# A change to a kernel

A Trainium2 kernel in raw Bass. Each change is traced through the code before it is run; then its result is given, and at the end why.

## The inputs

From the reference program:

~~~python
D_MODEL = 2048
BATCH = 1
SEQ = 256
DEPTH = 2
N_MIXERS = 4
DEEPNORM_ALPHA = (2.0 * DEPTH) ** 0.25
DEEPNORM_BETA = (8.0 * DEPTH) ** -0.25
LN_EPS = 1e-5
D_FF = 4 * D_MODEL
NEG_INF = -1e30
LRU_WIDTH = D_MODEL
LRU_BLOCKS = 8
LRU_BLOCK_W = LRU_WIDTH // LRU_BLOCKS
CONV_WIDTH = 4
LRU_C = 8.0
ATTN_HEAD_DIM = 128
ATTN_HEADS = D_MODEL // ATTN_HEAD_DIM
MOBA_BLOCK = 256
MOBA_TOPK = 3
MOBA_Q_CHUNK = 16
ROPE_THETA = 500000.0
ROPE_DIM = ATTN_HEAD_DIM // 4
RWKV_HEAD_DIM = 64
RWKV_HEADS = D_MODEL // RWKV_HEAD_DIM
RWKV_DECAY_LORA = 96
RWKV_AAA_LORA = 96
RWKV_GATE_LORA = 256
RWKV_LNX_EPS = 64e-5
POOL_WINDOWS = (2, 4, 8, 16)
POOL_GROUPS = len(POOL_WINDOWS)
POOL_GROUP_W = D_MODEL // POOL_GROUPS
kernel_name = "hybrid_rglru_moba_rwkv7_pool_deepnorm"
~~~

The reference program's inputs, by name, type and shape:

~~~text
x: float32 [1, 256, 2048]
ln_g: float32 [2, 2, 2048]
ln_b: float32 [2, 2, 2048]
mlp_w1: float32 [2, 2048, 8192]
mlp_w2: float32 [2, 8192, 2048]
rg_w_in: float32 [1, 2048, 4096]
rg_conv_w: float32 [1, 4, 2048]
rg_conv_b: float32 [1, 2048]
rg_gate_a_w: float32 [1, 8, 256, 256]
rg_gate_a_b: float32 [1, 8, 256]
rg_gate_x_w: float32 [1, 8, 256, 256]
rg_gate_x_b: float32 [1, 8, 256]
rg_lambda: float32 [1, 2048]
rg_w_out: float32 [1, 2048, 2048]
moba_w_qkv: float32 [1, 2048, 6144]
moba_w_out: float32 [1, 2048, 2048]
rwkv_mu: float32 [0, 6, 2048]
rwkv_w_rkv: float32 [0, 3, 2048, 2048]
rwkv_w0: float32 [0, 2048]
rwkv_w_w1: float32 [0, 2048, 96]
rwkv_w_w2: float32 [0, 96, 2048]
rwkv_a0: float32 [0, 2048]
rwkv_a_w1: float32 [0, 2048, 96]
rwkv_a_w2: float32 [0, 96, 2048]
rwkv_g_w1: float32 [0, 2048, 256]
rwkv_g_w2: float32 [0, 256, 2048]
rwkv_k_k: float32 [0, 2048]
rwkv_k_a: float32 [0, 2048]
rwkv_r_k: float32 [0, 32, 64]
rwkv_lnx_g: float32 [0, 2048]
rwkv_lnx_b: float32 [0, 2048]
rwkv_w_out: float32 [0, 2048, 2048]
pool_w: float32 [0, 4, 512, 512]
pool_scale: float32 [0, 2048]
~~~

## The kernel

This version passes the check below. Parts that the changes do not touch are left out, as marked.

~~~python
from contextlib import ExitStack
import numpy as np
import concourse.bass as bass
from concourse import mybir
F32 = mybir.dt.float32
F32R = mybir.dt.float32r
ALU = mybir.AluOpType
ACT = mybir.ActivationFunctionType
AX_X = mybir.AxisListType.X
P = 128
T = 256
D = 2048
NC = D // P
HALVES = T // P
GROUP = 4
NG = NC // GROUP
COLS = GROUP * P
KCH = 2
BLOCKS = NC // KCH
# ... lines 20 to 22 left out
AHEAD = 7
D_FF = 8192
SLABS = D_FF // D
# ... lines 26 to 29 left out
ROPE_HALF = 16
# ... lines 31 to 40 left out
B_QKV = B_MLP0 + 2 * SLABS * NG * BLOCKS
B_MO = B_QKV + 3 * NG * BLOCKS
# ... lines 43 to 47 left out
LATE = AHEAD + BLOCKS - 1
START = AHEAD + 2
NEXT = LATE + 3
# ... lines 51 to 54 left out
MOVES = 16 * GROUP * GROUP
PV_AT = BLOCKS + 1
W2_ORDER = [(t, kb) for lo, hi in ((0, HELD), (HELD, BLOCKS)) for t in range(2) for kb in range(lo, hi)]
W2_DONE = [W2_ORDER.index((t, BLOCKS - 1)) + 1 for t in range(2)]
C_LNG, C_LNB, C_CONVW, C_CONVB, C_BA, C_BX, C_LAM = 0, 64, 128, 192, 208, 224, 240
def build_trunk(nc, x, ln_g, ln_b, mlp_w1, mlp_w2, rg_w_in, rg_conv_w, rg_conv_b, rg_gate_a_w,
                rg_gate_a_b, rg_gate_x_w, rg_gate_x_b, rg_lambda, rg_w_out, moba_w_qkv, moba_w_out,
                rope, out):
    with ExitStack() as ctx:
        def sb(name, shape, dt=F32):
            return ctx.enter_context(nc.sbuf_tensor(name, shape, dt))
        def sem(name):
            return ctx.enter_context(nc.semaphore(name))
        xin = sb("xin", [P, NC, 2, T], F32R)
        hid = sb("hid", [P, NC, 2, T], F32R)
        gate = sb("gate", [P, NC * T])
        f1 = sb("f1", [P, NC * T])
        f2 = sb("f2", [P, NC * T])
        f3 = sb("f3", [P, NC * T])
        wst = sb("wst", [P, STAGE, BLK])
        wh = sb("wh", [P, SPLITS, BLK], F32R)
        wl = sb("wl", [P, SPLITS, BLK], F32R)
        prm = sb("prm", [P, 256])
        ident = sb("ident", [P, P])
# ... lines 79 to 85 stand in the diff
        tok = sb("tok", [P, 3, HALVES])
        stat = sb("stat", [P, 4, 8])
        ps = ctx.enter_context(nc.psum_tensor("ps", [P, 8, 512], F32))
        u3 = f1[:, :].rearrange("p (c t) -> p c t", t=T)
        r3 = f2[:, :].rearrange("p (c t) -> p c t", t=T)
        i3 = f3[:, :].rearrange("p (c t) -> p c t", t=T)
        acc = gate[:, :].rearrange("p (c t) -> p c t", t=T)
# ... lines 93 to 103 stand in the diff
        prob_out = f2[:, 1536:3072].rearrange("p (q n) -> p q n", q=GROUP)
        prob_quad = f2[:, 0:1536].rearrange("p (i n) -> p i n", i=GROUP)
        probt = f2[:, 1536:3072].rearrange("p (h n) -> p h n", n=3 * P)
        res = f1[:, :].rearrange("p (a n) -> p a n", a=HALVES)
        gain_row, bias_row = gate[:, 0:D], gate[:, D:2 * D]
        diag = f2[:, 0:4 * P].rearrange("p (h k n) -> p h k n", h=HALVES, k=2)
        norm_t = f3[:, :].rearrange("p (c t) -> p c t", t=T)
# ... lines 111 to 116 left out
        prm_loaded = sem("prm_loaded")
        wh_done = sem("wh_done")
        wl_done = sem("wl_done")
        mm_done = sem("mm_done")
# ... lines 121 to 159 left out
        ln_inv = sem("ln_inv")
        z_dve = sem("z_dve")
        z_pool = sem("z_pool")
        v_done = sem("v_done")
        x_hi = sem("x_hi")
        h0_ready = sem("h0_ready")
# ... lines 166 to 171 stand in the diff
        bias_ready = sem("bias_ready")
        exp_done = sem("exp_done")
        p_ready = sem("p_ready")
        v_stored = sem("v_stored")
        p_moved = sem("p_moved")
        pt_ready = sem("pt_ready")
# ... lines 178 to 181 left out
        q_ready = sem("q_ready")
        out_shift = sem("out_shift")
        diag_ready = sem("diag_ready")
        out_sum = sem("out_sum")
        out_act = sem("out_act")
        out_done = sem("out_done")
        stored = sem("stored")
        by_quad = nc.dram_tensor("sq_by_quad", (P, HALVES * COLS), F32, kind="Internal").ap()
        to_quad = by_quad.rearrange("(q t) (i n) -> i t q n", q=GROUP, i=GROUP)
        def part_moves(dst, src, of):
            return [(dst[q * 32:(q + 1) * 32, i, :], src[i * 32:(i + 1) * 32, q, :])
                    for i in of for q in range(GROUP)]
        def banks(half):
            return ps[:, 4 * half:4 * half + 4, :]
        def xt_bank(k):
            return ps[:, 4 + k % 4, :].rearrange("p (c t) -> p c t", t=T)
        def cols_of(w, first):
            return w.rearrange("(b k p) n -> b p k n", k=KCH, p=P)[:, :, :, bass.ds(first, COLS)]
        block = ctx.enter_context(nc.Block())
        @block.sync
        def _(sp):
            def load_block(src, kb, b):
                slot = kb % STAGE
                if b is not None:
                    sp.wait_ge(wl_done, b - (STAGE - 1))
                sp.dma_start(wst[:, slot, :].rearrange("p (k n) -> p k n", k=KCH), src)\
                  .then_inc(stage_full[slot], 16)
            def load_turn(w, col, b, also={}):
                col = sp.snap(col)
                src = cols_of(w, col)
                for kb in range(BLOCKS):
                    if kb in also:
                        also[kb]()
                    load_block(src[kb], kb, b + kb)
            w_in = rg_w_in[0]
            first = cols_of(w_in, D)
            x_src = x[0].rearrange("(a p) n -> p a n", p=P)
            for kb in range(BLOCKS):
                pair = slice(kb * KCH * P, (kb + 1) * KCH * P)
                sp.dma_start(res[:, :, pair], x_src[:, :, pair]).then_inc(x_loaded[kb], 16)
                if kb > 1:
                    load_block(first[kb], kb, None if kb < STAGE else kb)
            for dst, src in ((f2[0:64, 0:P], ln_g.rearrange("a b (c p) -> (a b c) p", p=P)),
                             (f2[64:128, 0:P], ln_b.rearrange("a b (c p) -> (a b c) p", p=P)),
                             (f2[0:64, P:2 * P], rg_conv_w.rearrange("l k (c p) -> (l k c) p", p=P)),
                             (f2[64:80, P:2 * P], rg_conv_b.rearrange("l (c p) -> (l c) p", p=P)),
# ... lines 228 to 234 stand in the diff
            for gb in range(BLOCKS):
                w = (rg_gate_a_w, rg_gate_x_w)[(gb // 2) % 2]
                n0 = (gb // 4) * 4 + (gb % 2) * 2
                sp.wait_ge(wl_done, B_GATES + gb - (STAGE - 1))
                sp.dma_start(wst[:, gb % STAGE, :].rearrange("p (k n) -> p k n", n=LRU_W),
                             w[0, n0:n0 + 2].rearrange("n (k p) v -> p (n k) v", p=P))\
                  .then_inc(stage_full[gb % STAGE], 16)
            with sp.Fori(0, NG) as t:
                load_turn(w_in, t * COLS, B_G + t * BLOCKS)
            load_turn(rg_w_out[0], 0, B_RO)
            sp.wait_ge(h_ready, NG)
            for g in range(NG):
                cols = slice(g * COLS, (g + 1) * COLS)
                sp.dma_start(res[:, :, cols], x_src[:, :, cols]).then_inc(x_again[g], 16)
            with sp.Fori(1, NG) as t:
                load_turn(rg_w_out[0], t * COLS, B_RO + t * BLOCKS)
            def load_rows(n):
                if n == 0:
                    sp.wait_ge(pair_ready, R_RO + BLOCKS)
                else:
                    sp.wait_ge(prepped, NG * (n + 1))
                for dst, src in ((gain_row, ln_g), (bias_row, ln_b)):
                    sp.dma_start(dst, src[n // 2, n % 2:n % 2 + 1, :].to_broadcast([P, D]))\
                      .then_inc(rows_loaded, 16)
            def load_mlp(layer, b0, sq0, free):
                w2 = mlp_w2[layer].rearrange("(s r) n -> s r n", r=D)
                def squares_out(s, t):
                    sp.wait_ge(psum_free, free + s * (2 * NG) + t + 1)
                    for i in range(GROUP):
                        sp.dma_start(to_quad[i], sqr[i * 32:(i + 1) * 32, :, :]).then_inc(sq_out, 16)
                def squares_back(s, t):
                    sp.wait_ge(sq_out, (sq0 + s * NG + t + 1) * (16 * GROUP))
                    sp.dma_start(quad, by_quad.rearrange("p (i n) -> p i n", i=GROUP)).then_inc(sq_back, 16)
                def load_w2(s, t, b):
                    slab = sp.snap(s + 0)
                    col = sp.snap(t * COLS)
                    for kb in range(BLOCKS):
                        src = w2[bass.ds(slab, 1), kb * KCH * P:(kb + 1) * KCH * P, bass.ds(col, COLS)]
                        load_block(src.rearrange("s (k p) n -> p (s k) n", p=P), kb, b + kb)
                def load_w2_pair(s, b, also):
                    slab = sp.snap(s + 0)
                    for n, (t, kb) in enumerate(W2_ORDER):
                        if n in also:
                            also[n]()
                        src = w2[bass.ds(slab, 1), kb * KCH * P:(kb + 1) * KCH * P, t * COLS:(t + 1) * COLS]
                        load_block(src.rearrange("s (k p) n -> p (s k) n", p=P), n, b + n)
                with sp.Fori(0, SLABS) as s:
                    def squares(t):
                        return {2: lambda: squares_out(s, t), 3: lambda: squares_back(s, t)}
                    with sp.Fori(0, 2) as t:
                        load_turn(mlp_w1[layer], s * D + t * COLS, b0 + s * SLAB_BLOCKS + t * BLOCKS)
                    for t in range(2, NG):
                        load_turn(mlp_w1[layer], s * D + t * COLS, b0 + s * SLAB_BLOCKS + t * BLOCKS, squares(t - 2))
                    bw = b0 + NG * BLOCKS + s * SLAB_BLOCKS
                    load_w2_pair(s, bw, {**squares(2), **{BLOCKS + n: f for n, f in squares(3).items()}})
                    with sp.Fori(2, NG) as t:
                        load_w2(s, t, bw + t * BLOCKS)
            load_rows(0)
# ... lines 293 to 298 stand in the diff
                    sp.dma_start(dst, src).then_inc(qk_moved, 16)
            def move_p(g):
                sp.wait_ge(p_ready, g + 1)
                for dst, src in part_moves(prob_quad, prob_out, (0, 1)):
                    sp.dma_start(dst, src).then_inc(p_moved, 16)
            for g in range(NG):
                k_before = {2: lambda: move_qk(g - 1, 1)} if g else {}
                p_before = {3: lambda: move_p(g - 1)} if g else {}
                for part, also in enumerate((k_before, p_before, {2: lambda: move_qk(g, 0)})):
                    load_turn(moba_w_qkv[0], part * D + g * COLS, B_QKV + (3 * g + part) * BLOCKS, also)
# ... lines 309 to 315 left out
            with sp.Fori(2, NG) as t:
                load_turn(moba_w_out[0], t * COLS, B_MO + t * BLOCKS)
            load_mlp(1, B_MLP1, SLABS * NG, T_MLP1)
            for h in range(HALVES):
                for g in range(1, NG):
                    sp.wait_ge(out_done, h * (NG - 1) + g)
                    cols = slice(g * COLS, (g + 1) * COLS)
                    sp.dma_start(out[0, h * P:(h + 1) * P, cols], res[:, h, cols]).then_inc(stored, 16)
            sp.wait_ge(stored, 16 * HALVES * NG)
        @block.gpsimd
        def _(pool):
# ... lines 327 to 332 left out
            for lo, base, n in ((0, 0, P), (P, P, 2 * P)):
                pool.affine_select(out=maskt[:, lo:lo + n], in_=maskt[:, lo:lo + n],
                                   compare_op=ALU.is_ge, fill=NEG, base=base,
                                   pattern=[[-1, n]], channel_multiplier=1).then_inc(consts, 1)
            for n in range(3):
                for g in (2, 3):
                    cols = slice(g * COLS, (g + 1) * COLS)
                    pool.wait_ge(ln_inv, 2 * n + 1)
                    pool.tensor_scalar(res[:, 0, cols], res[:, 0, cols], mv[:, 0, 0:1], rstd[:, 0:1],
                                       ALU.subtract, ALU.mult).then_inc(z_pool, 1)
        @block.tensor
        def _(pe):
            one_by_one = [(n, low) for n in range(GROUP) for low in range(2)]
            by_twos = [(n, low) for m in range(0, GROUP, 2) for low in range(2) for n in (m, m + 1)]
            def turn(src, half, b, ready, between={}, halved=False):
                dst = banks(half)
                for kb in range(BLOCKS):
# ... lines 350 to 356 left out
                    for c in range(kb * KCH, (kb + 1) * KCH):
# ... lines 358 to 360 left out
                        for n, low in (by_twos if kb == 0 else one_by_one):
                            w = slice(c % KCH * COLS + n * P, c % KCH * COLS + (n + 1) * P)
                            if low:
                                mm = pe.matmul(dst[:, n, 0:T], wl[:, s, w], src[:, c, 0, :],
                                               start=False, stop=(c == NC - 1))
                            else:
                                pe.matmul(dst[:, n, :], wh[:, s, w], src[:, c, :, :], start=(c == 0), stop=False)
                    mm.then_inc(mm_done, 1)
            def token_step(src, first, a, c, part, low, at=None):
                s = (c // KCH if at is None else at) % SPLITS
                w = slice(c % KCH * COLS, (c % KCH + 1) * COLS)
                dst = ps[:, first + a, :]
# ... lines 373 to 375 left out
            def token_turn(src, first, b, ready, between={}):
                for kb in range(BLOCKS):
# ... lines 378 to 385 left out
                    mm.then_inc(mm_done, 1)
            def last_token_turn(b, ready, n):
                for a in range(HALVES):
                    for kb in range(BLOCKS):
# ... lines 390 to 395 left out
                        if a == 1:
                            mm.then_inc(mm_done, 1)
# ... lines 398 to 415 left out
            def parameters():
                pe.wait_ge(prm_loaded, 16 * 8)
# ... lines 418 to 434 left out
            for gt in range(4):
                dst = banks(gt % 2)
# ... lines 437 to 440 left out
                for half in range(2):
                    gb = 2 * gt + half
                    pe.wait_ge(pair_ready, R_CONV + 4 * (gt // 2) + 2 * half + 2)
# ... lines 444 to 457 left out
                    mm.then_inc(mm_done, 1)
# ... lines 459 to 497 left out
            def begun_token_turn(n, b, ready):
                for kb in range(BLOCKS):
# ... lines 500 to 508 left out
                    mm.then_inc(mm_done, 1)
            def scores(g):
                S = banks(1)
                pe.wait_ge(qk_ready, 2 * g + 2)
# ... lines 513 to 518 left out
            def weighted(g):
                pe.wait_ge(pt_ready, g + 1)
# ... lines 521 to 527 left out
            def output_sums(free):
# ... lines 529 to 531 left out
                for h in range(HALVES):
                    pe.matmul(ps[:, h, :], ident[:, :], bias_row[:, 0:COLS], start=True, stop=False)
                for h in range(HALVES):
                    pe.wait_ge(diag_ready, 2 * h + 2)
                    pe.matmul(ps[:, h, :], diag[:, h, 0, :], res[:, h, 0:COLS], start=False, stop=False)
                    pe.matmul(ps[:, h, :], diag[:, h, 1, :], gain_row[:, 0:COLS], start=False, stop=True)\
# ... lines 538 to 547 left out
            def held_pair(src, b, ready, free, between={}):
                for n, (t, kb) in enumerate(W2_ORDER):
# ... lines 550 to 555 left out
                    for c in range(kb * KCH, (kb + 1) * KCH):
                        for part, low in ((0, 0), (1, 0), (0, 1)):
                            for a in range(HALVES):
                                mm = token_step(src, 4 * t, a, c, part, low, n)
                    mm.then_inc(mm_done, 1)
# ... lines 561 to 592 left out
            out_unit(B_RO, R_RO, T_RO, 0)
            mlp(B_MLP0, R_LN0, R_SQ0, T_MLP0, 1)
            for g in range(NG):
                b = B_QKV + 3 * g * BLOCKS
                own, other = 2 * (g % 2), 2 * (1 - g % 2)
                if g == 0:
# ... lines 599 to 608 stand in the diff
        @block.scalar
        def _(act):
            def split_hi(b, turn_no, off):
                slot = off % STAGE
                act.wait_ge(stage_full[slot], turn_no * (16 * BLOCKS // STAGE) + 16 * (off // STAGE + 1))
                if not (isinstance(b, int) and b + off < SPLITS):
                    act.wait_ge(mm_done, b + (off - (SPLITS - 1)))
                act.activation(wh[:, off % SPLITS, :], wst[:, slot, :], ACT.Copy).then_inc(wh_done, 1)
            def splits(b, turn_no, lo=AHEAD, hi=AHEAD + BLOCKS):
                for off in range(lo, hi):
                    split_hi(b, turn_no, off)
            def take_hl(half, b, dst, done):
                act.wait_ge(mm_done, b + BLOCKS)
                act.activation(dst, banks(half)[:, :, T:2 * T], ACT.Copy).then_inc(done, 1)
            first = cols_of(rg_w_in[0], D)
            for q, landed in enumerate((first_half, stage_full[0])):
                act.dma_start(wst[:, 0, q * COLS:(q + 1) * COLS], first[0, :, q, :]).then_inc(landed, 16)
            act.dma_start(wst[:, 1, :].rearrange("p (k n) -> p k n", k=KCH), first[1]).then_inc(stage_full[1], 16)
# ... lines 627 to 638 left out
            def conv_hi_part(g):
                act.wait_ge(conv_link, (g + 1) * (CONV - 1))
                rows = slice(g * GROUP, (g + 1) * GROUP)
                act.activation(hid[:, rows, 0, :], acc[:, rows, :], ACT.Copy).then_inc(conv_hi, 1)
            def conv_start(g):
                act.wait_ge(psum_free, T_U + g + 1)
                for c in range(g * GROUP, (g + 1) * GROUP):
                    tap = C_CONVW + (CONV - 1) * NC + c
                    ins = act.activation(acc[:, c, :], u3[:, c, :], ACT.Identity,
                                         scale=prm[:, tap:tap + 1], bias=prm[:, C_CONVB + c:C_CONVB + c + 1])
                ins.then_inc(conv_begun, 1)
            for t in range(NG):
# ... lines 651 to 659 left out
                splits(b, t, AHEAD + CONV if t else BLOCKS, LATE)
                take_hl(t % 2, b, u3[:, t * GROUP:(t + 1) * GROUP, :], hl_copied)
                splits(b, t, LATE)
            conv_start(NG - 1)
            for gt in range(4):
                splits(B_GATES, B_GATES // BLOCKS, AHEAD + 2 * gt, AHEAD + 2 * gt + 1)
                act.wait_ge(mm_done, B_GATES + 2 * gt + 2)
                dst, bias = ((r3, C_BA), (i3, C_BX))[gt % 2]
                for o in range(8):
                    c = (gt // 2) * 8 + o
                    sg = act.activation(dst[:, c, :], banks(gt % 2)[:, o // 2, (o % 2) * T:(o % 2 + 1) * T],
# ... lines 671 to 713 left out
            def norm_value(n, h, g):
                bank = 6 + g % 2 if h == 0 else 4 + g
                act.wait_ge(xt_done, STEPS * (n + 1) + h * NG + g + 1)
                for q in range(GROUP):
                    c = g * GROUP + q
                    gain, bias = C_LNG + n * NC + c, C_LNB + n * NC + c
                    ins = act.activation(norm_t[:, c, h * P:(h + 1) * P], ps[:, bank, q * P:(q + 1) * P], ACT.Identity,
                                         scale=prm[:, gain:gain + 1], bias=prm[:, bias:bias + 1])
                ins.then_inc(v_done, 1)
# ... lines 723 to 727 left out
            def last_pair(b, no, n):
                splits(b, no, START, NEXT - 1)
                b, no = b + BLOCKS, no + 1
                if n == 2:
                    act.wait_ge(prepped, NG * (n + 1))
                    for dst, src in ((gain_row, ln_g), (bias_row, ln_b)):
                        act.dma_start(dst, src[1, 0:1, :].to_broadcast([P, D])).then_inc(rows_loaded, 16)
# ... lines 735 to 745 left out
                if n == 3:
                    output_half(1)
                    for h in range(HALVES):
                        act.wait_ge(out_sum, h + 1)
                        act.activation(res[:, h, 0:COLS], ps[:, h, :], ACT.Copy).then_inc(out_act, 1)
# ... lines 751 to 758 left out
            def out_unit(b0, n):
                if n == 0:
                    act.activation(tok[:, 1, 0:1], eps[:, 0:1], ACT.Sqrt)
                    splits(b0, b0 // BLOCKS, START, NEXT)
                else:
                    splits(b0, b0 // BLOCKS, START, LATE + 2)
                    weighted_hi(NG - 1)
                    act.activation(tok[:, 1, 0:1], eps[:, 0:1], ACT.Sqrt)
                    splits(b0, b0 // BLOCKS, LATE + 2, NEXT)
                splits(b0 + BLOCKS, b0 // BLOCKS + 1, START, NEXT)
                last_pair(b0 + 2 * BLOCKS, b0 // BLOCKS + 2, n)
            def mlp(b0, sq, n):
# ... lines 771 to 773 left out
                def w1_turns(s):
                    for t in range(NG):
                        b, no = b0 + s * SLAB_BLOCKS + t * BLOCKS, b0 // BLOCKS + s * (2 * NG) + t
                        splits(b, no, START, START + 1)
                        if t:
                            squares_hi(s, t - 1)
                        splits(b, no, START + 1, LATE)
                        act.wait_ge(mm_done, b + BLOCKS)
                        if t:
                            act.wait_ge(sq_turned, sq + s * NG + t)
                        for a in range(HALVES):
                            by_part = sqr.rearrange("p q (c a r) -> p a c q r", c=GROUP, a=HALVES)[:, a]
                            by_col = banks(t % 2)[:, a, :].rearrange("p (c q r) -> p c q r", c=GROUP, q=GROUP)
                            act.activation(by_part, by_col, ACT.Relu).then_inc(sq_relu, 1)
                        splits(b, no, LATE, NEXT)
                def w2_turns(s, last):
                    for t in range(last):
                        b, no = b0 + NG * BLOCKS + s * SLAB_BLOCKS + t * BLOCKS, b0 // BLOCKS + NG + s * (2 * NG) + t
                        splits(b, no, START, START + 1)
                        if t == 0:
                            squares_hi(s, NG - 1)
                        splits(b, no, START + 1, NEXT)
# ... lines 796 to 799 left out
                if n == 3:
                    act.wait_ge(prepped, NG * (n + 1))
                    for dst, src in ((gain_row, ln_g), (bias_row, ln_b)):
                        act.dma_start(dst, src[1, 1:2, :].to_broadcast([P, D])).then_inc(rows_loaded, 16)
# ... lines 804 to 808 left out
            mlp(B_MLP0, 0, 1)
            def take_qk(g, part, first):
                act.wait_ge(mm_done, B_QKV + (3 * g + part + 1) * BLOCKS)
                if part == 0 and g:
                    act.wait_ge(pt_ready, g)
# ... lines 814 to 823 stand in the diff
                    act.dma_start(dst, src).then_inc(qk_moved, 16)
            def exponentials(g):
                act.wait_ge(bias_ready, g + 1)
                for h in range(GROUP):
                    for a, cols in enumerate((slice(0, P), slice(P, 3 * P))):
                        ex = act.activation(prob[:, h, cols], prob[:, h, cols], ACT.Exp, scale=QK_SCALE,
                                            bias=stat[:, h, 2 + a:3 + a], accum_out=stat[:, h, 4 + a:5 + a])
                ex.then_inc(exp_done, 1)
            def move_p(g):
                act.wait_ge(p_ready, g + 1)
                for dst, src in part_moves(prob_quad, prob_out, (2, 3)):
                    act.dma_start(dst, src).then_inc(p_moved, 16)
            def weighted_hi(g):
                act.wait_ge(pv_done, g + 1)
                act.activation(hid[:, g * GROUP:(g + 1) * GROUP, 0, :],
                               ps[:, 6:8, :].rearrange("p b (c t) -> p (b c) t", t=T), ACT.Copy).then_inc(pv_hi, 1)
            for g in range(NG):
                b, no = B_QKV + 3 * g * BLOCKS, B_QKV // BLOCKS + 3 * g
                own, other = 2 * (g % 2), 2 * (1 - g % 2)
                splits(b, no, START, LATE + 1)
                take_qk(g, 0, own)
                splits(b, no, LATE + 1, NEXT)
                b, no = b + BLOCKS, no + 1
                splits(b, no, START, START + 1)
                if g:
                    weighted_hi(g - 1)
                splits(b, no, START + 1, LATE + 1)
                take_qk(g, 1, other)
                splits(b, no, LATE + 1, NEXT)
                b, no = b + BLOCKS, no + 1
                splits(b, no, START, LATE + 1)
                act.wait_ge(mm_done, b + BLOCKS)
                act.activation(vg, ps[:, own:own + 2, :], ACT.Copy).then_inc(v_stored, 1)
                exponentials(g)
                splits(b, no, LATE + 1, NEXT)
# ... lines 859 to 862 left out
        def _(dve):
            def split_lo(b, off):
                dve.wait_ge(wh_done, b + (off + 1))
                if not (isinstance(b, int) and b + off < SPLITS):
                    dve.wait_ge(mm_done, b + (off - (SPLITS - 1)))
                dve.tensor_tensor(wl[:, off % SPLITS, :], wst[:, off % STAGE, :], wh[:, off % SPLITS, :],
                                  ALU.subtract).then_inc(wl_done, 1)
            def splits(b, lo=AHEAD, hi=AHEAD + BLOCKS):
                for off in range(lo, hi):
                    split_lo(b, off)
            def add_hh(half, dst, copied, n):
                dve.wait_ge(copied, n)
                return dve.tensor_tensor(dst, dst, banks(half)[:, :, 0:T], ALU.add)
            for k in range(BLOCKS):
                rows = slice(k * KCH, (k + 1) * KCH)
# ... lines 878 to 880 left out
                if k == 0:
                    for q, (copied, done) in enumerate(((first_hi, first_lo), (wh_done, wl_done))):
                        half = slice(q * COLS, (q + 1) * COLS)
                        dve.wait_ge(copied, 1)
                        dve.tensor_tensor(wl[:, 0, half], wst[:, 0, half], wh[:, 0, half], ALU.subtract)\
# ... lines 886 to 888 left out
            links = [0]
            def link(ins):
                links[0] += 1
                ins.then_inc(sp_link, 1)
                dve.wait_ge(sp_link, links[0])
            lam = prm[:, C_LAM:C_LAM + NC]
            absl, y, den, s, z, p, neg8, pos4 = (small[:, k, :] for k in range(8))
            def softplus_abs():
                dve.wait_ge(prm_t, 1)
                dve.tensor_copy(prm[:, :], ps[:, 4, 0:256]).then_inc(prm_ready, 1)
# ... lines 899 to 908 left out
            def softplus_series():
# ... lines 910 to 916 left out
                dve.tensor_scalar(pos4, p, LRU_C / 2, None, ALU.mult).then_inc(sp_ready, 1)
            def conv_step(g, k):
# ... lines 919 to 922 left out
                for q in range(GROUP):
                    c = g * GROUP + q
                    col = C_CONVW + (CONV - 1 - k) * NC + c
                    ins = dve.scalar_tensor_tensor(out=acc[:, c, k:T], in0=u3[:, c, 0:T - k],
                                                   scalar=prm[:, col:col + 1], in1=acc[:, c, k:T],
                                                   op0=ALU.mult, op1=ALU.add)
                ins.then_inc(conv_link, 1)
# ... lines 930 to 956 left out
            def gated_input(g):
                rows = slice(g * GROUP, (g + 1) * GROUP)
                dve.wait_ge(sig_done, 2 * (g // 2) + 2)
                dve.tensor_tensor(i3[:, rows, :], i3[:, rows, :], acc[:, rows, :], ALU.mult).then_inc(ui_ready, 1)
            def root(g):
                rows = slice(g * GROUP, (g + 1) * GROUP)
                dve.wait_ge(rec_root, g + 1)
                dve.scalar_tensor_tensor(out=r3[:, rows, :], in0=u3[:, rows, :], scalar=1.0,
                                         in1=r3[:, rows, :], op0=ALU.add, op1=ALU.mult).then_inc(rec_link, 1)
                dve.wait_ge(ui_ready, g + 1)
                dve.wait_ge(rec_link, g + 1)
                dve.tensor_tensor(i3[:, rows, :], i3[:, rows, :], r3[:, rows, :], ALU.mult).then_inc(b_ready, 1)
            def states(g):
                dve.wait_ge(b_ready, g + 1)
                for c in range(g * GROUP, (g + 1) * GROUP):
                    ins = dve.tensor_tensor_scan(out=r3[:, c, :], data0=u3[:, c, :], data1=i3[:, c, :],
                                                 initial=0.0, op0=ALU.mult, op1=ALU.add)
                ins.then_inc(h_ready, 1)
# ... lines 975 to 1006 left out
            def prepare(n, g):
# ... lines 1008 to 1011 left out
                else:
                    dve.wait_ge(rows_loaded, 32 * (n + 1))
                    dve.wait_ge(xt_done, STEPS * (n + 2))
                    dve.scalar_tensor_tensor(
                        out=res[:, :, cols_for(g)], in0=res[:, :, cols_for(g)], scalar=ALPHA,
                        in1=gain_row[:, cols_for(g)].unsqueeze(1).to_broadcast([P, HALVES, COLS]),
                        op0=ALU.mult, op1=ALU.mult).then_inc(res_link, 1)
                    dve.wait_ge(res_link, NG * n + g + 1)
                    dve.scalar_tensor_tensor(
                        out=res[:, :, cols_for(g)],
                        in0=bias_row[:, cols_for(g)].unsqueeze(1).to_broadcast([P, HALVES, COLS]), scalar=ALPHA,
                        in1=res[:, :, cols_for(g)], op0=ALU.mult, op1=ALU.add).then_inc(prepped, 1)
            def add_turn(half, b, cols):
                dve.wait_ge(mm_done, b + BLOCKS)
# ... lines 1026 to 1031 left out
            def last_turn(b, free, n):
                g = NG - 1
                def add_half(h):
                    if h == 0:
                        dve.wait_ge(ln_half, n + 1)
                    else:
                        dve.wait_ge(mm_done, b + BLOCKS)
                    ins = dve.tensor_tensor(res[:, h, cols_for(g)], res[:, h, cols_for(g)], ps[:, 4 + h, :], ALU.add)
                    if h == 0:
                        ins.then_inc(ln_added, 1)
                        dve.wait_ge(ln_added, n + 1)
                    else:
                        ins.then_inc(psum_free, 1)
# ... lines 1045 to 1052 left out
                def z(h, g):
                    dve.tensor_scalar(res[:, h, cols_for(g)], res[:, h, cols_for(g)], mv[:, h, 0:1], rstd[:, h:h + 1],
                                      ALU.subtract, ALU.mult).then_inc(z_dve, 1)
# ... lines 1056 to 1068 left out
                def finish(h):
                    for g in range(1, NG):
                        dve.scalar_tensor_tensor(out=res[:, h, cols_for(g)], in0=res[:, h, cols_for(g)],
                                                 scalar=mv[:, h, 0:1], in1=gain_row[:, cols_for(g)],
                                                 op0=ALU.subtract, op1=ALU.mult).then_inc(out_link, 1)
# ... lines 1074 to 1078 left out
                    for g in range(1, NG):
                        dve.wait_ge(out_link, (NG - 1) * h + g)
                        dve.scalar_tensor_tensor(out=res[:, h, cols_for(g)], in0=res[:, h, cols_for(g)],
                                                 scalar=rstd[:, h:h + 1], in1=bias_row[:, cols_for(g)],
                                                 op0=ALU.mult, op1=ALU.add).then_inc(out_done, 1)
# ... lines 1084 to 1111 left out
            def softmax_end(g):
# ... lines 1113 to 1115 left out
                by_part = prob_out.rearrange("p q (h k r) -> p k h q r", k=3, r=32)
                for k in range(3):
                    a = min(k, 1)
                    ins = dve.tensor_tensor(by_part[:, k],
# ... lines 1120 to 1122 left out
                ins.then_inc(p_ready, 1)
            def turn_p(g):
                dve.wait_ge(p_moved, MOVES * (g + 1))
                dve.transpose(f2[:, 1536:3072].rearrange("p (b i t) -> p i b t", i=GROUP, t=32),
                              prob_quad.rearrange("p i (b r) -> p i b r", r=32)).then_inc(pt_ready, 1)
# ... lines 1128 to 1165 left out
            def mlp(b0, sq, free, n):
# ... lines 1167 to 1170 left out
                def squares_lo(s, t):
                    rows = slice(t * GROUP, (t + 1) * GROUP)
# ... lines 1173 to 1175 left out
                def with_squares(s, t, b):
                    turn_squares(s, t)
                    splits(b, START, START + 1)
                    squares_lo(s, t)
                    splits(b, START + 1, LATE)
                def w1_turns(s):
                    for t in range(NG):
# ... lines 1183 to 1185 left out
                        else:
                            splits(b, START, LATE)
                        dve.wait_ge(sq_relu, (sq + s * NG + t + 1) * HALVES)
                        dve.tensor_tensor(sqr, sqr, sqr, ALU.mult).then_inc(psum_free, 1)
                        splits(b, LATE, NEXT)
                def w2_turn(s, t, b):
                    held = (W2_DONE[0] - BLOCKS, W2_DONE[1] - 2 * BLOCKS)
                    if t == 0:
                        with_squares(s, NG - 1, b)
                        splits(b, LATE, LATE + held[0])
                    elif t == 1:
                        splits(b, LATE + held[0] - BLOCKS, LATE)
                    else:
                        splits(b, START, LATE)
                def add_w2(s, t, b):
                    add_turn(t % 2, b + (W2_DONE[t] - (t + 1) * BLOCKS if t < 2 else 0), cols_for(t))
                    if t:
                        splits(b, LATE, NEXT)
# ... lines 1204 to 1218 left out
                for t in range(NG):
# ... lines 1220 to 1227 left out
                    else:
                        add_turn(t % 2, b, cols_for(t))
                        splits(b, LATE, NEXT - 1)
                    statistics(t, turns + 1)
                    if n == 3 and t == 0:
                        dve.wait_ge(rows_loaded, 32 * 4)
                        dve.wait_ge(ln_stat, 8 * n + HALVES)
                        dve.tensor_tensor(res[:, :, cols_for(0)], res[:, :, cols_for(0)],
                                          gain_row[:, cols_for(0)].unsqueeze(1).to_broadcast([P, HALVES, COLS]),
# ... lines 1237 to 1278 stand in the diff
                                  maskt[:, :].unsqueeze(1).to_broadcast([P, GROUP, 3 * P]), ALU.add)\
                   .then_inc(att_link, 1)
                dve.wait_ge(att_link, 3 * g + 1)
                dve.tensor_reduce(stat[:, :, 0:1], prob[:, :, 0:P], AX_X, ALU.max)
                dve.tensor_reduce(stat[:, :, 1:2], prob[:, :, P:3 * P], AX_X, ALU.max)\
                   .then_inc(att_link, 1)
                dve.wait_ge(att_link, 3 * g + 2)
                dve.tensor_scalar(stat[:, :, 2:4], stat[:, :, 0:2], -QK_SCALE, None, ALU.mult)\
                   .then_inc(bias_ready, 1)
                splits(b, START + 4, LATE + 1)
                softmax_end(g)
                splits(b, LATE + 1, NEXT)
            out_unit(B_MO, T_MO, 2)
            mlp(B_MLP1, SLABS * NG, T_MLP1, 3)
_INS = ["x", "ln_g", "ln_b", "mlp_w1", "mlp_w2", "rg_w_in", "rg_conv_w", "rg_conv_b", "rg_gate_a_w",
        "rg_gate_a_b", "rg_gate_x_w", "rg_gate_x_b", "rg_lambda", "rg_w_out", "moba_w_qkv", "moba_w_out"]
def rope_table():
# ... lines 1296 to 1302 stand in the diff
    nc = _bacc.Bacc("TRN2", target_bir_lowering=False, num_devices=1, dynamic_dma_scratch_size=8192)
    arrays, args = {}, []
    given = {n: inputs[n] for n in _INS}
    given["rope"] = rope_table()
    for name, value in given.items():
        a = np.ascontiguousarray(value)
# ... lines 1309 to 1311 left out
    out = nc.dram_tensor("out_dram", (1, T, D), F32, kind="ExternalOutput").ap()
# ... lines 1313 to 1315 left out
~~~

## The check

Each version is built for the chip and then run in the instruction-level simulator with its race detector on. The run must end, and the outputs must be finite and agree with the reference within bounds. A version can fail by a data race, a semaphore race, a deadlock, NaN or inf, wrong values, a read of memory that it has not written, or a refusal by the build. The simulator fills memory that was never written with NaN and refuses most reads of bytes that still belong to an earlier tile. The race detector takes semaphore waits and drains, with what follows from them, as order. Queue order serves between TensorE's matmuls and transposes, except in the row-tile case below; on another engine it does not order a compute instruction's write after an earlier compute instruction's read, whatever the distance. It also counts as data races, when nothing orders them, two engines on one PSUM bank and 32-partition quadrant, reads included; two matmuls from different row tiles of one tiling mode into one bank and quadrant; and two Pool instructions in which different Q7 cores both read or both write the same 16 partitions, the cores being counted from each operand's start partition. A wait on an engine's compute instruction covers its earlier compute instructions. Most reads of SBUF or PSUM bytes last written under another tensor's name are refused, padding included.

## Change 1, to the kernel above

~~~diff
--- before.py
+++ after.py
@@ -79,7 +79,7 @@
         eps = sb("eps", [P, 1])
         ones = sb("ones", [P, P])
         maskt = sb("maskt", [P, 3 * P])
-        ropet = sb("ropet", [32, 2, T])
+        ropet = sb("ropet", [P, HALVES, 2, 32])
         small = sb("small", [P, 8, NC])
         bnst = sb("bnst", [P, HALVES, NG, 6])
         mv = sb("mv", [P, HALVES, 2])
@@ -93,11 +93,10 @@
         qg = f3[:, 0:1024].rearrange("p (c t) -> p c t", t=T)
         kg = f3[:, 1024:2048].rearrange("p (c t) -> p c t", t=T)
         vg = f3[:, 2048:3072].rearrange("p (a n) -> p a n", a=HALVES)
-        rot = f3[:, 3072:4096].rearrange("p (c t) -> p c t", t=T)
         sqr = f2[:, 0:1024].rearrange("p (q n) -> p q n", q=GROUP)
         quad = f2[:, 1024:2048].rearrange("p (i n) -> p i n", i=GROUP)
         sq_t = f2[:, 2048:3072].rearrange("p (c t) -> p c t", t=T)
-        cosd = f2[:, 3072:4096].rearrange("p (c t) -> p c t", t=T)
+        cosd, rot = (f2[:, k:k + 256].rearrange("p (a c r) -> p a c r", a=HALVES, r=32) for k in (3072, 3328))
         qk_out = f2[:, 0:1024].rearrange("p (q n) -> p q n", q=GROUP)
         qk_quad = f3[:, 3072:4096].rearrange("p (i n) -> p i n", i=GROUP)
         prob = f2[:, 0:1536].rearrange("p (h n) -> p h n", n=3 * P)
@@ -166,6 +165,7 @@
         qk_evict = sem("qk_evict")
         qk_moved = sem("qk_moved")
         qk_link = sem("qk_link")
+        qk_rotated = sem("qk_rotated")
         qk_ready = sem("qk_ready")
         scores_done = sem("scores_done")
         att_link = sem("att_link")
@@ -228,7 +228,7 @@
                              (f2[80:96, P:2 * P], rg_gate_a_b.rearrange("l n (c p) -> (l n c) p", p=P)),
                              (f2[96:112, P:2 * P], rg_gate_x_b.rearrange("l n (c p) -> (l n c) p", p=P)),
                              (f2[112:128, P:2 * P], rg_lambda.rearrange("l (c p) -> (l c) p", p=P)),
-                             (ropet[:, :, :], rope)):
+                             (ropet[:, :, :, :], rope.rearrange("(a p) s r -> p a s r", p=P))):
                 sp.dma_start(dst, src).then_inc(prm_loaded, 16)
             with sp.Fori(1, NG) as t:
                 load_turn(w_in, D + t * COLS, B_U + t * BLOCKS)
@@ -293,6 +293,7 @@
             load_mlp(0, B_MLP0, 0, T_MLP0)
             def move_qk(g, part):
                 sp.wait_ge(qk_evict, HALVES * (2 * g + part + 1))
+                sp.wait_ge(qk_rotated, 2 * g + part + 1)
                 if 2 * g + part:
                     sp.wait_ge(qk_ready, 2 * g + part)
                 for dst, src in part_moves(qk_quad, qk_out, (0, 1)):
@@ -599,10 +600,12 @@
                     begun_token_turn(1, b, R_LN1)
                 else:
                     pe.wait_ge(qk_evict, HALVES * 2 * g)
+                    pe.wait_ge(qk_rotated, 2 * g)
                     token_turn(xin, own, b, R_LN1)
                     pe.wait_ge(v_stored, g)
                 token_turn(xin, other, b + BLOCKS, R_LN1, {1: lambda: weighted(g - 1)} if g else {})
                 pe.wait_ge(qk_evict, HALVES * (2 * g + 1))
+                pe.wait_ge(qk_rotated, 2 * g + 1)
                 token_turn(xin, own, b + 2 * BLOCKS, R_LN1, {BLOCKS - 1: lambda: scores(g)})
             out_unit(B_MO, R_ATT, T_MO, 2)
             mlp(B_MLP1, R_LN2, R_SQ1, T_MLP1, 3)
@@ -814,10 +817,11 @@
                 if part:
                     act.wait_ge(qk_moved, MOVES * (2 * g + 1))
                 for a in range(HALVES):
-                    by_part = qk_out.rearrange("p q (c a r) -> p a c q r", c=GROUP, a=HALVES)[:, a]
-                    by_col = ps[:, first + a, :].rearrange("p (c q r) -> p c q r", c=GROUP, q=GROUP)
+                    by_part = qk_out.rearrange("p q (c a r) -> p a c q r", c=GROUP, a=HALVES)[:, a, :, 1:GROUP]
+                    by_col = ps[:, first + a, :].rearrange("p (c q r) -> p c q r", c=GROUP, q=GROUP)[:, :, 1:GROUP]
                     act.activation(by_part, by_col, ACT.Copy).then_inc(qk_evict, 1)
                 act.wait_ge(qk_evict, HALVES * (2 * g + part + 1))
+                act.wait_ge(qk_rotated, 2 * g + part + 1)
                 if 2 * g + part:
                     act.wait_ge(qk_ready, 2 * g + part)
                 for dst, src in part_moves(qk_quad, qk_out, (2, 3)):
@@ -1237,42 +1241,50 @@
                                           ALU.mult).then_inc(q_ready, 1)
             out_unit(B_RO, T_RO, 0)
             mlp(B_MLP0, 0, T_MLP0, 1)
-            cos_t = ropet[:, 0:1, :].to_broadcast([32, GROUP, T])
-            sin_t = ropet[:, 1:2, :].to_broadcast([32, GROUP, T])
-            swap = [k ^ ROPE_HALF for k in range(32)]
+            cos_t, sin_t = (ropet[:, :, k, :].unsqueeze(2).to_broadcast([P, HALVES, GROUP, 32]) for k in range(2))
             dve.wait_ge(consts, 6)
-            def rotate(g, part, dst):
-                links = 3 * (2 * g + part)
+            dve.wait_ge(prm_loaded, 16 * 8)
+            def rotate(g, part, first):
+                n = 2 * g + part
+                dve.wait_ge(mm_done, B_QKV + (3 * g + part + 1) * BLOCKS)
+                if n:
+                    dve.wait_ge(qk_rotated, n)
+                x = ps[:, first:first + 2, :].rearrange("p a (c n) -> p a c n", n=P)
+                dve.tensor_tensor(cosd, x[:, :, :, 0:32], cos_t, ALU.mult)
+                for lo, other in ((0, ROPE_HALF), (ROPE_HALF, 0)):
+                    half, swapped = slice(lo, lo + ROPE_HALF), slice(other, other + ROPE_HALF)
+                    ins = dve.tensor_tensor(rot[:, :, :, half], x[:, :, :, swapped], sin_t[:, :, :, half], ALU.mult)
+                ins.then_inc(qk_link, 1)
+                dve.wait_ge(qk_link, n + 1)
+                if part == 0 and g:
+                    dve.wait_ge(pt_ready, g)
+                if part:
+                    dve.wait_ge(qk_moved, MOVES * (2 * g + 1))
+                dve.tensor_tensor(qk_out[:, 0, :].rearrange("p (c a r) -> p a c r", a=HALVES, r=32), cosd, rot,
+                                  ALU.add).then_inc(qk_rotated, 1)
+            def turn_qk(g, part, dst):
                 dve.wait_ge(qk_moved, MOVES * (2 * g + part + 1))
                 dve.transpose(dst.rearrange("p c (a i t) -> p i (c a) t", a=HALVES, t=32),
-                              qk_quad.rearrange("p i (b r) -> p i b r", r=32)).then_inc(qk_link, 1)
-                dve.wait_ge(qk_link, links + 1)
-                dve.tensor_tensor(cosd[0:32, :, :], dst[0:32, :, :], cos_t, ALU.mult)
-                dve.stream_shuffle(rot[0:32, :, :], dst[0:32, :, :], swap).then_inc(qk_link, 1)
-                dve.wait_ge(qk_link, links + 2)
-                dve.tensor_tensor(rot[0:32, :, :], rot[0:32, :, :], sin_t, ALU.mult).then_inc(qk_link, 1)
-            def rotated(g, part, dst):
-                dve.wait_ge(qk_link, 3 * (2 * g + part) + 3)
-                dve.tensor_tensor(dst[0:32, :, :], cosd[0:32, :, :], rot[0:32, :, :], ALU.add).then_inc(qk_ready, 1)
+                              qk_quad.rearrange("p i (b r) -> p i b r", r=32)).then_inc(qk_ready, 1)
             for g in range(NG):
                 b = B_QKV + 3 * g * BLOCKS
+                own, other = 2 * (g % 2), 2 * (1 - g % 2)
+                splits(b, START, START + 2)
                 if g:
-                    splits(b, START, START + 2)
                     turn_p(g - 1)
-                    splits(b, START + 2, NEXT)
-                else:
-                    splits(b, START, NEXT)
+                splits(b, START + 2, LATE + 1)
+                rotate(g, 0, own)
+                splits(b, LATE + 1, NEXT)
                 b += BLOCKS
                 splits(b, START, START + 2)
                 if g:
                     weighted_lo(g - 1)
-                rotate(g, 0, qg)
-                splits(b, START + 2, START + 3)
-                rotated(g, 0, qg)
-                splits(b, START + 3, NEXT)
+                turn_qk(g, 0, qg)
+                splits(b, START + 2, LATE + 1)
+                rotate(g, 1, other)
+                splits(b, LATE + 1, NEXT)
                 b += BLOCKS
-                rotate(g, 1, kg)
-                rotated(g, 1, kg)
+                turn_qk(g, 1, kg)
                 splits(b, START, START + 4)
                 dve.wait_ge(scores_done, g + 1)
                 dve.tensor_tensor(prob, banks(1)[:, :, 0:3 * P],
@@ -1296,7 +1308,7 @@
     inv = np.float32(500000.0) ** (-np.arange(0, 32, 2, dtype=np.float32) / np.float32(32))
     ang = np.arange(T, dtype=np.float32)[None, :] * inv.astype(np.float32)[:, None]
     cos, sin = np.cos(ang).astype(np.float32), np.sin(ang).astype(np.float32)
-    return np.stack([np.concatenate([cos, cos]), np.concatenate([-sin, sin])], axis=1)
+    return np.stack([np.concatenate([cos, cos]), np.concatenate([-sin, sin])], axis=1).T
 def kernel(**inputs):
     import concourse.bacc as _bacc
     from concourse.bass_utils import run_bass_kernel_spmd as _run
~~~

### Trace

1. The hunks in order.
- `ropet` goes from `[32, 2, T]` to `[P, HALVES, 2, 32]`.
- The `rot` view leaves f3. `cosd` and `rot` become 256-column views of f2 at 3072 and 3328.
- A semaphore `qk_rotated` is added.
- The rope DMA uses the new layout; `prm_loaded` keeps its count.
- SP `move_qk` adds a wait on `qk_rotated`.
- PE adds `qk_rotated` waits before it reuses banks.
- ACT `take_qk` copies only q = 1..3 of each head, from banks first and first+1, and waits `qk_rotated` before its DMAs.
- DVE `rotate` now reads PSUM banks first and first+1 and writes `qk_out[:, 0, :]`. `turn_qk` is a plain transpose, and the loop places `rotate` before LATE+1.
- `rope_table` gains `.T`.

2. Does the rope layout agree? `np.stack` of two (32, 256) arrays on axis 1 gives (32, 2, 256), and `.T` gives (256, 2, 32). The view `(a p) s r -> p a s r` gives (128, 2, 2, 32), equal to `ropet`. Token a*128+p is also how the token-major banks are laid out: bank first+a, partition p. The DMA still raises `prm_loaded` by 16, and `dve.wait_ge(prm_loaded, 16 * 8)` covers the first DVE read. Space: `ropet` is 2*256*4 = 2048 bytes per partition before and 2*2*32*4 = 512 bytes after, so it shrinks.

3. Is the arithmetic right? `x` is (p, a, c, n) with n = 128, one head per c. `cosd` takes columns 0..31 times cos. `rot[..., 0:16]` takes x[16:32] times sin[0:16], which holds -sin. `rot[..., 16:32]` takes x[0:16] times +sin. That matches k ^ 16 of the old shuffle. The result goes to `qk_out[:, 0, :]` as (c a r), which is the q = 0 row of ACT's old pattern. ACT writes rows 1..3, so the two writes are disjoint and together fill the old contents.

4. Are the operands legal? Each tensor_tensor multiply has one PSUM input and one SBUF input. The Trainium skill's PSUM page allows one tensor input from PSUM, so this holds. The patterns have a partition dim and three free dims, fp32 throughout. The final add reads two SBUF views starting at partition 0, the same quadrant.

5. Are the f2 scratch columns free? `prob` and `prob_quad` end at 1536, `probt` at 3072, and `sq_t` at 3072. The new `cosd` covers 3072..3327 and `rot` 3328..3583. For n = 1, the write to `cosd` follows `dve.wait_ge(qk_rotated, n)`, which covers the previous add's reads. The add itself follows `dve.wait_ge(qk_link, n + 1)`, which covers the cosd and both rot writes. With n from 0 to 7, `qk_link` runs 1..8.

6. Is the write to `qk_out[:, 0, :]` ordered after its older readers? For g = 1, part 0, `dve.wait_ge(pt_ready, 1)` follows the transpose that read `prob_quad` in f2[0:1536]. For part 1, `qk_moved >= MOVES*(2g+1)` means all 16 moves of the q part have read it. For g = 0, part 0, the MLP left f2[0:1024] as sqr; its DMAs to `by_quad` are followed by `sq_back`, whose wait in `turn_squares` is left out but must exist for the transpose. The SP and ACT moves then wait on both `qk_evict` and `qk_rotated` for their source.

7. Can the loop deadlock? At g = 0, DVE runs `splits(b, START, LATE + 1)`, offsets 9..14, then waits `mm_done` at B_QKV+8. PE needs blocks up to b+7, already split. PE goes on to `other` without needing rotation at g = 0. For part 1, `rotate(g, 1, other)` waits `qk_moved` 16*(2g+1) moves, already waited by `turn_qk(g, 0, qg)`. That move needs SP to reach load 2 of part 2, after load b+17, which waits wl_done b+17-(STAGE-1). DVE has split up to b+8+11 before `turn_qk`, so the wait is met. At g = 3 the same offsets apply, and `pt_ready` 3 comes from `turn_p(2)` earlier in the same turn. No cycle appears.

8. Are PE's writes to the banks after both readers? For g = 1, `own` is 2, last used by g = 0's k turn, and PE waits `qk_evict >= 4` and `qk_rotated >= 2`. Within a group, `own` is reused for v after `qk_evict >= 2*(2g+1)` and `qk_rotated >= 2g+1`. Both readers are covered; the PE side closes.

9. Are the two readers kept apart from each other? ACT runs `act.wait_ge(mm_done, B_QKV + (3 * g + part + 1) * BLOCKS)`, then for a in 0..1 reads `ps[:, first + a, :]`. DVE runs `dve.wait_ge(mm_done, B_QKV + (3 * g + part + 1) * BLOCKS)`, then reads `ps[:, first:first + 2, :]` three times. At g = 0, part 0: both wait B_QKV+8, and both read banks 0 and 1 on all 128 partitions. The columns differ (ACT 32..127 of each head, DVE 0..31), but the Trainium skill's PSUM page says that ScalarE read with VectorE read on one bank and quadrant collides, disjoint columns included.

10. Does another wait order them? ACT's `qk_rotated` wait stands after its activations, before the DMAs. DVE has no `qk_evict` wait anywhere in `rotate`. DVE's split waits up to LATE+1 reach `wh_done` increments that ACT issued before `take_qk`; ACT's next splits come after it, and DVE only meets those in `splits(b, LATE + 1, NEXT)`, after `rotate`. In the other direction, ACT's split at offset 14 waits `stage_full` and `mm_done` for earlier blocks, and neither depends on rotate. For g = 0, part 1 (banks 2 and 3), both sides wait `qk_moved >= MOVES`, DVE's reads even before its own wait in `rotate` though after `turn_qk`; again nothing lies between the reads. The same holds at g = 3.

11. Could DVE's reads end before ACT's by construction? The add precedes the increment of `qk_rotated` to n+1, and ACT waits for that value only after its copies. So neither order is enforced.

12. Weighing: values, layouts, capacity, PE reuse and progress all close. The remaining fault is the ACT and DVE reads of banks first and first+1, unordered from g = 0, part 0 and repeated in all eight turns. They are released by the same semaphore value, and the check counts reads. The forecast is a data race of the PSUM bank kind, met at the first q turn.

Verdict before the run: it fails with a data race (chance of passing: 4 in 100).

### Result

The version failed with a data race.

~~~text
PsumBankConflict: PSUM bank conflict (core 0): DVE READ(ps) and the earlier Activation READ(ps) both use PSUM bank 0, partitions 0-31, and nothing orders them: the earlier instruction is Activation instruction #611 and engine DVE is only synchronized with Activation instructions through #610.
Prior Instruction I-11676 : ACT Activation wait:S[mm_done]>=368 out=[dt.float32@f2_set+256:[[4096, 128], [64, 4], [256, 3], [1, 32]]] in=[dt.float32@ps_set+32:[[4096, 128], [128, 4], [1, 96]], 0, 1, 0] func=ActivationFunctionType.Copy  update:S[qk_evict]++1
Current Instruction I-14533 : DVE TensorTensor wait:S[mm_done]>=368 out=[dt.float32@f2_set+3072:[[4096, 128], [1, 256]]] in=[dt.float32@ps_set:[[4096, 128], [128, 8], [1, 32]], dt.float32@ropet_set:[[128, 128], [64, 2], [0, 4], [1, 32]]] op=AluOpType.mult 
~~~

## Trying a fix

Steps 9 and 10 found this: Activation #611 (I-11676) and DVE I-14533 both read bank 0 on mm_done>=368; DVE knows Activation only through #610. `rotate` must wait for both copies of its turn before its PSUM reads; in `rotate`, one wait serves all eight turns.

~~~diff
--- before.py
+++ after.py
@@ -1248,4 +1248,5 @@
                 n = 2 * g + part
                 dve.wait_ge(mm_done, B_QKV + (3 * g + part + 1) * BLOCKS)
+                dve.wait_ge(qk_evict, HALVES * (n + 1))
                 if n:
                     dve.wait_ge(qk_rotated, n)
~~~

With HALVES = 2 the new wait asks for 2 to 16, exactly the `qk_evict` increments through each turn, so both ACT reads precede all three DVE reads. ACT waits for `qk_rotated` only after its copies, and its earlier `pt_ready` and `qk_moved` waits do not need this rotation, so no cycle forms. ACT's own `qk_evict` wait orders later increments. A fault hidden behind the first, perhaps in left-out lines, remains the main risk. Chance of passing: 91 in 100.

The patched version passed the check.

The pass confirms that ordering the two evacuating engines removes the conflict, with no second fault under the check; the patched version was not run on a chip. The patch cures the fault and keeps the whole change. It gives up only the overlap of ACT's copies with DVE's PSUM reads in a turn. The `mm_done` wait left beside it is now redundant, since `qk_evict` implies it. No other printed place needs mending.

## Why change 1 failed

The rule goes by PSUM bank and 32-partition quadrant, reads included. It comes from the check's text. In the original kernel only ACT read these banks here, and the rotation worked on `dst` in SBUF, after the moves that `qk_moved` counts.

A chip could be harmed where the two reads overlap in time: the PSUM page measured overlapping ScalarE and VectorE reads of one bank and quadrant, disjoint columns included, giving `PSUM_COLLISION` and mostly wrong data. This kernel on a chip: not run.

The trace in hindsight. Steps 9 and 10 decided it, and both hold.

Step 6 rested on left-out lines: the wait on `sq_back` "must exist" is a guess. Step 7's "up to b+8+11" fits only as an exclusive bound: the last offset of `splits(b, START, START + 2)` is 10. Step 7 leaves `STAGE` unprinted, though its conclusion does not need the value.

The first result stops at the first pair, so alone it does not settle the doubts about values, progress or the reuse of `qk_out`. The patched version keeps those lines and passes, which bears them out with the added wait in place. That the conflict recurs in all eight turns follows from the code; no run showed it.

To carry over. When two engines access the same PSUM bank and 32-partition quadrant, reads included, check that waits or drains order one access before the other, in either order: a shared wait on the matmul, or disjoint columns, does not order them.
